# A change to a kernel

A Trainium2 kernel in raw Bass. Each change is traced through the code before it is run; then its result is given, and at the end why.

## The inputs

From the reference program:

~~~python
D_MODEL = 1024
BATCH = 1
SEQ = 512
DEPTH = 1
CHUNK = 64
Q_BLOCK = 128
EPS = 1e-6
SB_HEADS = 8
SB_HEAD_DIM = 64
SB_WIDTH = SB_HEADS * SB_HEAD_DIM
MLA_HEADS = 8
MLA_NOPE_DIM = 64
MLA_ROPE_DIM = 32
MLA_V_DIM = 64
MLA_Q_LORA = 384
MLA_KV_LORA = 256
MLA_QK_DIM = MLA_NOPE_DIM + MLA_ROPE_DIM
MLA_WIDTH = MLA_HEADS * MLA_V_DIM
ROPE_THETA = 10000.0
N_BRANCH = 2
IN_SPLIT_SIZES = (SB_WIDTH, SB_WIDTH, SB_WIDTH, SB_WIDTH,
                  MLA_Q_LORA, MLA_KV_LORA, MLA_ROPE_DIM, MLA_WIDTH,
                  N_BRANCH * D_MODEL)
IN_COLS = sum(IN_SPLIT_SIZES)
DEPTH_2 = 2
N_MIXERS = 2
N_HEADS = 16
HEAD_DIM = D_MODEL // N_HEADS
CONV_WIDTH = 3
D_FF = 4 * D_MODEL
PLE_DIM = 256
N_ATTN = (DEPTH_2 + 1) // 2
N_CONV = DEPTH_2 // 2
RMS_EPS = 1e-6
NEG_INF = -1e30
_drawn_inputs = setup_inputs
def setup_inputs(seed=0):
    out = dict(first_inputs(seed))
    for name, value in second_inputs(seed + 1).items():
        if name != "x":
            out[name + "_2"] = value
    return out
def setup_inputs(seed=0):
    import zlib
    import numpy as np
    out = dict(_drawn_inputs(seed))
    spreads = {}
    factors = {'norm_in_g': 8.0, 'b_gate': 5.283, 'q_norm_g': 8.0, 'kv_norm_g': 8.0, 'norm_f_g': 4.138}
    for name, (base, spread) in spreads.items():
        noise = np.random.default_rng([zlib.crc32(name.encode()), seed]).standard_normal(out[name].shape)
        drawn = base * np.exp(spread * noise) if base else spread * noise
        out[name] = __import__('jax').numpy.asarray(drawn.astype(out[name].dtype))
    for name, factor in factors.items():
        out[name] = (out[name] * factor).astype(out[name].dtype)
    return out
~~~

## The kernel

This version passes the check below. Parts that the changes do not touch are left out, as marked.

~~~python
from contextlib import ExitStack
import concourse.bass as bass
import numpy as np
from concourse import mybir
F32 = mybir.dt.float32
F32R = mybir.dt.float32r
BF16 = mybir.dt.bfloat16
ALU = mybir.AluOpType
ACT = mybir.ActivationFunctionType
AX = mybir.AxisListType.X
P = 128
S = 512
D = 1024
KT = D // P
TT = S // P
HD = 64
# ... lines 17 to 19 left out
ROPE = 32
# ... lines 21 to 25 left out
MASKED = -float(2.0 ** 100)
SOFTPLUS_LINEAR = 20.0
UNIT = 2048
CONST_COLS = dict(ident=128, ones=128, sel=16, rope=S, strict=128, tri=128, negones=128, foxmask=128, sbmask=128,
                  mlarows=2 * S)
# ... lines 31 to 37 stand in the diff
    for name, n in CONST_COLS.items():
        out[name] = slice(at, at + n)
        at += n
    return out, at
def constants():
    cols, width = const_offsets()
    c = np.zeros((P, width), np.float32)
    row, col = np.arange(P)[:, None], np.arange(P)[None, :]
    c[:, cols["ident"]] = np.eye(P)
    c[:, cols["tri"]] = np.where(row >= col, -1.0, 0.0)
    c[:, cols["negones"]] = -1.0
    c[:, cols["ones"]] = 1.0
    c[:, cols["strict"]] = np.where(row < col, 1.0, 0.0)
    c[:, cols["sbmask"]] = np.where(row < col, 0.0, MASKED)
    c[:, cols["foxmask"]] = np.where(col <= row, 0.0, MASKED)
    token = np.arange(S)[None, :]
    tile, second = token // P == np.arange(TT)[:, None], token % P >= CHUNK
    c[0:TT, cols["mlarows"]] = np.concatenate([tile & ~second, np.where(tile & second, MASKED, 0.0)], axis=1)
    for h in range(FOX_HEADS):
        c[h, cols["sel"].start + h] = 1.0
        c[32 + h, cols["sel"].start + h] = 1.0
    half = ROPE // 2
    inv_freq = (np.float32(10000.0) ** (-np.arange(half, dtype=np.float32) / np.float32(half))).astype(np.float32)
    ang = np.arange(S, dtype=np.float32)[None, :] * inv_freq[:, None]
    cos, sin = np.cos(ang), np.sin(ang)
    c[0:64, cols["rope"]] = 1.0
    c[64:96, cols["rope"]] = np.concatenate([cos, cos])
    c[96:128, cols["rope"]] = np.concatenate([-sin, sin])
    return c
SB_Q, SB_K, SB_V, SB_GATE, C_Q = 0, 512, 1024, 1536, 2048
# ... lines 68 to 70 left out
UNIT_GROUPS = [
    ("sb_qk", 4, 2, 1), ("sb_v", 2, 4, 1), ("sb_gate", 2, 2, 1),
# ... lines 73 to 75 left out
    ("o_mla", 2, 4, 1), ("w_out", 4, 2, 1), ("fox_qk", 2, 2, 2), ("fox_v", 3, 4, 1),
    ("fox_qk_next", 5, 2, 2), ("fox_v_last", 1, 2, 1), ("fox_qk_last", 1, 2, 2),
    ("fox_out", 4, 2, 2),
    ("mlp0", 32, 2, 1), ("ple_gate0", 4, 2, 1),
    ("conv_in", 12, 2, 1), ("conv_out", 4, 2, 1),
    ("mlp1", 32, 2, 1), ("ple_gate1", 4, 2, 1),
]
EXTRA_TILES = {"sb_qk": 2 + KT, "fox_v": 1, "fox_out": 2, "mlp0": 4, "ple_gate0": 4, "conv_out": 2, "mlp1": 4,
               "ple_gate1": 4}
FILLERS = ("mlp0", "ple_gate0", "mlp1", "ple_gate1")
# ... lines 86 to 90 left out
        self.landed = []
# ... lines 92 to 105 left out
class Place:
    def __init__(self, tab, name, j, i=0, per=0, passes=1, ahead=0):
        assert per % 2 == 0
        self.tab, self.i, self.per, self.passes = tab, i, per, passes
        self.at = tab.first[name] + j + ahead
        self.slot = self.at % 2
        self.exists = self.at < tab.count
        self.u = self.at + per * i
    def column(self, column, v):
        step = 0
        if self.passes > 1 and self.per:
            step = column[v + self.per] - column[v]
            assert all(column[v + self.per * n] == column[v] + step * n for n in range(self.passes))
        return column[v] + step * self.i
    @property
    def landed(self):
        return self.column(self.tab.landed, self.at)
    @property
    def tile(self):
        return self.column(self.tab.tile, self.at)
    @property
    def bank(self):
        assert self.passes == 1 or not self.per or (self.tab.tile[self.at + self.per] - self.tab.tile[self.at]) % 4 == 0
        return self.tab.tile[self.at] % 4
    @property
    def freed(self):
        if self.at < 2:
            return None
        return self.tab.end[self.at - 2] if self.passes == 1 else self.column(self.tab.tile, self.at - 1)
# ... lines 135 to 137 left out
    def add(self, name, k=1):
        self.n[name] = self.n.get(name, 0) + k
        return self.n[name]
    def __getitem__(self, name):
        return self.n.get(name, 0)
def hybrid_block_kernel(nc, ins, out):
    tab = UnitTable()
    ccols, cwidth = const_offsets()
    ctx = ExitStack()
    with ctx:
        def sb(name, shape, dt=F32):
            return ctx.enter_context(nc.sbuf_tensor(name, shape, dt))
        def sem(name):
            return ctx.enter_context(nc.semaphore(name))
        raw = sb("raw_weights", [P, 2, UNIT])
        wsp = sb("split_weights", [P, 2, 2, UNIT], F32R)
        act_a = sb("act_a", [P, 2, KT, S], F32R)
# ... lines 155 to 167 left out
        tmp = sb("tmp", [P, 4, S])
# ... lines 169 to 177 left out
        banks = [ctx.enter_context(nc.psum_tensor(f"bank{i}", [P, S], F32)) for i in range(8)]
# ... lines 179 to 186 left out
        G_F, G_BGATE, G_Q, G_KV, G_IN = 120, 128, 144, 147, 149
        vec_raw = work[:, 8 * S:8 * S + 3 * P].rearrange("p (a n) -> p a n", a=3)
        def wt(i):
            return work[:, bass.ds(i * S, S)]
        X = 24
        def col(c):
# ... lines 193 to 205 stand in the diff
        const_split = sem("const_split")
        prologue_ready = sem("prologue_ready")
        stash_saved = sem("stash_saved")
        stash_back = sem("stash_back")
        sq_done = sem("sq_done")
# ... lines 211 to 216 left out
        x_ready = sem("x_ready")
        in_hi = sem("in_hi")
        in_ready = sem("in_ready")
# ... lines 220 to 257 left out
        for kind in ("sb", "mla", "fox"):
            ATT[kind] = {n: sem(f"{kind}_{n}") for n in (
# ... lines 260 to 269 left out
        conv_in = by_k(ins["w_conv_in_2"][0])
        def slot_of(s, k, n):
            return raw[:, s, 0:k * n].rearrange("p (k n) -> p k n", k=k)
        def first_bank(tile):
            return banks[4 + tile % 4]
# ... lines 275 to 290 left out
        DVE_FOX = "m0 m1 c0 c1 m2 y0 p0 m3 m4 p1 c2 s2 c3 p2 p3 m5 m6 m7 y1 p4 p5 g0 p6 p7 x0 x1 s3 g1"
        PE_NEAR = "z0 z1 z2 g0 g1 t0 t1 z3 g2 z4 t2 z5 g3 t3 z6 g4 t4 t5 v0 g5 z7 g6 g7 t6 t7 v1"
        ACT_NEAR = "y0 e0 e1 p0 p1 e2 w0 w1 e3 p2 p3 e4 e5 e6 p4 p5 y1 r0 e7 p6 p7 s2 r1"
        DVE_NEAR = "m0 m1 m2 m3 p0 y0 c0 c1 p1 p2 m4 m5 p3 m6 c2 p4 y1 m7 p5 g0 x0 x1 p6 p7 c3 s2 g1"
        PE_LAST = "z0 z1 z2 t0 z3 g0 t1 g1 t2 g2 t3 z4 z5 z6 g3 t4 z7 g4 v0 t5 g5 t6 t7 g6 v1"
        ACT_LAST = "o0 o1 e0 s1 p0 e1 y0 e2 o2 e3 p1 o3 w0 p2 y1 o4 p3 e4 o5 w1 e5 o6 e6 e7 p4 p5 r0 p6 p7 r1"
        DVE_LAST = "m0 o0 m1 m2 o1 p0 m3 s1 o2 y0 p1 o3 c0 p2 m4 o4 y1 p3 o5 m5 c1 m6 m7 c2 c3 p4 p5 o6 g0 p6 p7 g1"
        ACT_MLA_LAST = "e0 e1 y1 p0 e2 p1 w0 e3 p2 p3 w1 e4 e5 p4 o0 e6 p5 o1 e7 p6 r0 p7 o2 r1"
        DVE_MLA_LAST = "m0 m1 m2 m3 p0 p1 p2 m4 p3 m5 c0 c1 c2 y1 m6 p4 c3 m7 p5 o0 p6 g0 o1 p7 x0 x1 o2 g1"
# ... lines 300 to 309 left out
        def steps(order):
            return [(w[0], int(w[1:])) for w in order.split()]
        TILES = {"sb": dict(q=0, k=4, v=8, gate=12), "mla": dict(q=8, k=16, v=28, gate=24), "fox": dict(q=0, k=8, v=16)}
# ... lines 313 to 315 left out
        SCALE = {"sb": HD ** -0.5, "fox": HD ** -0.5, "mla": QK ** -0.5}
        def both_parts(hh, second):
            if hh:
                rows = act_b[:, :, 4:6, :]
                return rows[:, :, 0, :] if second == 2 else act_b[:, :, :, :].rearrange("p a k n -> p (a k) n")[:, 4:14:9, :]
# ... lines 321 to 325 left out
        def halves(hh):
            return slice(hh * HD, (hh + 1) * HD), slice((1 - hh) * HD, (2 - hh) * HD)
# ... lines 328 to 334 left out
        def projection_raw(following):
            at = 18 if following.startswith("mlp") else 8
            return work[:, at * S:(at + 2) * S]
        def projection(hl):
            return head_v[:, hl, :, :, :].rearrange("p a k n -> p (a k n)")
        def output_tile(kind, i):
            return wt(TILES[kind]["k"] + 2 * i if kind == "mla" else TILES[kind]["q"] + i)
# ... lines 342 to 352 stand in the diff
        BOTH = 5
        FIRST_UNITS = [(u, k) for k in range(BOTH) for u in (0, 1)] + [(u, k) for u in (0, 1) for k in range(BOTH, KT)]
        SUM_BEFORE = (1, KT - 2)
        SCALED = 4
        OUT_X, OUT_E, EG = 8, X, 16
        def token_major(at):
            return work[:, at * S:(at + KT) * S].rearrange("p (a n) -> p a n", a=TT)
        def valid(kt):
            return slice(kt * P, S)
        def stick_hi(act, A, h, r, offset):
# ... lines 363 to 368 left out
            nc.scalar.activation(act_b[:, 0, kt, valid(kt)], tmp[:, kt, valid(kt)], ACT.Copy).then_inc(A["part_hi"], 1)
        @block.sync
        def _(sp):
            def load(pl, dst, src, first=True):
                if first and pl.at >= 2:
                    sp.wait_ge(w_split, pl.u - 1)
                    sp.nop(nofuse=True)
                sp.dma_start(dst, src).then_inc(raw_landed[pl.slot], 16)
            def loop(name, passes, per, source, k=KT, n=256):
                with sp.Fori(0, passes) as i:
                    for j in range(per):
                        pl = Place(tab, name, j, i, per, passes)
                        load(pl, slot_of(pl.slot, k, n), source(i, j))
# ... lines 382 to 405 stand in the diff
                .then_inc(late_landed, 16)
            row = 0
            for name, n in (("norm_f_g", 8), ("b_gate", 16), ("q_norm_g", 3), ("kv_norm_g", 2)):
                v = ins[name] if name == "norm_f_g" else ins[name][0]
                sp.dma_start(vec_raw[row:row + n, 1, :], rows(v, n)).then_inc(late_landed, 16)
# ... lines 411 to 414 left out
            sp.dma_start(wf_raw[:, :].rearrange("p (k n) -> p k n", k=KT),
                         attn_in[:, :, 3 * D:3 * D + FOX_HEADS]).then_inc(late_landed, 16)
            with sp.Fori(1, 2) as i:
                for j in range(2):
                    pl = Place(tab, "sb_qk", j, i, 2, 2)
                    sp.wait_ge(w_split, pl.u - 1)
                    sp.nop(nofuse=True)
                    sp.dma_start(slot_of(pl.slot, KT, 256), w_in_cols(SB_Q)(i, j)).then_inc(raw_landed[pl.slot], 16)
            sp.wait_ge(in_ready, KT)
            sp.dma_start(x_stash, work[:, X * S:(X + KT) * S]).then_inc(stash_saved, 16)
            loop("sb_v", 1, 2, w_in_cols(SB_V))
            loop("sb_gate", 1, 2, w_in_cols(SB_GATE))
            loop("gate0", 2, 2, w_in_cols(GATES))
            for name, c in (("mla_gate", MLA_GATE), ("c_qkv", C_Q)):
                for j in range(2):
                    pl = Place(tab, name, j)
                    load(pl, slot_of(pl.slot, KT, 256), w_in[:, :, c + 256 * j:c + 256 * j + 256])
            pl = Place(tab, "c_rope", 0)
            load(pl, slot_of(pl.slot, KT, 160), w_in[:, :, C_Q + 512:MLA_GATE])
            o_sb = by_k(ins["w_o_sb"][0])
            for j in range(2):
                pl = Place(tab, "o_sb", j)
                load(pl, slot_of(pl.slot, 4, 512), o_sb[:, :, 512 * j:512 * j + 512])
# ... lines 438 to 447 left out
            for j in range(2):
                pl = Place(tab, "q_up", j)
                for h in range(4):
                    src = q_up[:, :, QK * (4 * j + h):QK * (4 * j + h + 1)]
                    dst = raw[:, pl.slot, 0:3 * 512].rearrange("p (k h n) -> p k h n", k=3, h=4)[:, :, h, :]
                    if h == 0:
                        load(pl, dst[:, :, 0:96], src)
                    else:
                        load(pl, dst[:, :, 0:96], src, first=False)
# ... lines 457 to 476 left out
            for j in range(4):
                if j == 2:
                    sp.wait_ge(ATT["mla"]["o_ready"], MLA_HEADS // 2)
                    sp.dma_start(work[:, X * S:(X + KT) * S], x_stash).then_inc(stash_back, 16)
# ... lines 481 to 524 left out
            def load_out(pl, j):
                for part in range(2):
                    rows = slice(4 * part, 4 * part + 4)
# ... lines 528 to 553 left out
            sp.wait_ge(x_ready, 2 * KT)
            load_projection("ple_gate0", 0, 1)
            embed_gate(0)
            sp.wait_ge(x_ready, 3 * KT)
            embedding(1)
            def conv_source(i, j):
                part, half = j % 3, j // 3
                return conv_in[:, :, bass.ds((D, 2 * D, 0)[part] + 512 * i + 256 * half, 256)]
            loop("conv_in", 2, 6, conv_source)
            conv_out = by_k(ins["w_conv_out_2"][0])
            loop("conv_out", 2, 2, lambda i, j: conv_out[:, :, bass.ds(512 * i + 256 * j, 256)])
            load_projection("mlp1", 1, 0)
            mlp(1)
            sp.wait_ge(x_ready, 5 * KT)
            load_projection("ple_gate1", 1, 1)
            embed_gate(1)
            for a in range(TT):
                for half in range(2):
                    cols = slice(half * D // 2, (half + 1) * D // 2)
                    sp.wait_ge(out_tile, 2 * a + half + 1)
                    sp.dma_start(out[0, a * P:(a + 1) * P, cols], token_major(OUT_X)[:, a, cols]).then_inc(out_saved, 16)
            sp.wait_ge(out_saved, 16 * 2 * TT)
        @block.tensor
        def _(pe):
            n = Steps()
            def weights(pl, hl, a, b):
                return wsp[:, pl.slot, hl, a:b]
# ... lines 581 to 585 left out
            def three(dst, w, a, first, last, done=None):
# ... lines 587 to 589 left out
                if done is not None:
                    mm.then_inc(done, 1)
            def unit(pl, k_tiles, width, m_tiles, x, ready=None, by_tile=False, start=0, whole=None, first_m=0):
                pe.wait_ge(w_split, pl.u + 1)
                end = whole or k_tiles
                order = [(k, m) for k in range(start, k_tiles) for m in range(first_m, m_tiles)]
                if by_tile:
                    order.sort(key=lambda km: km[1])
                for k, m in order:
                    if ready and m == 0:
                        pe.wait_ge(ready[0], ready[1] + k + 1)
                    if k == 0:
                        empty(pl.tile, m)
                    c = k * width + m * P
                    three(bank(pl, m)[:, :], [weights(pl, hl, c, c + P) for hl in (0, 1)],
# ... lines 605 to 619 stand in the diff
                            pe.wait_ge(in_ready, ready + k + 1)
                        first_tiles(pl, k)
            def first_tiles(pl, k):
                for m in range(2):
                    c = k * 256 + m * P
                    three(bank(pl, m)[:, :], [weights(pl, hl, c, c + P) for hl in (0, 1)],
                          [from_a(hl, k) for hl in (0, 1)], k == 0, k == KT - 1, tile_done if k == KT - 1 else None)
            def first_units(name, ready):
                units = [Place(tab, name, u) for u in (0, 1)]
                halved = HALVED[name]
                halves = n.add("halves", len(halved))
                for u, k in FIRST_UNITS:
# ... lines 632 to 634 left out
                    if k == 0 and u in halved:
                        pe.wait_ge(half_split, halves if u == 0 else halves - len(halved) + 1)
                    if k == (KT // 2 if u in halved else 0):
# ... lines 638 to 641 left out
                    if u == 0:
                        pe.wait_ge(in_ready, ready + k + 1)
                    first_tiles(pl, k)
            def beside(pl, share, read=None, ready=None, dst=banks[6:]):
                if share == 0:
                    pe.wait_ge(w_split, pl.u + 1)
                    pe.wait_ge(tile_read, pl.tile if read is None else read)
                if ready:
                    pe.wait_ge(ready, share + 1)
                for m in range(2):
                    c = share * 256 + m * P
                    three(dst[m][:, :], [weights(pl, hl, c, c + P) for hl in (0, 1)],
                          [from_a(hl, share) for hl in (0, 1)], share == 0, share == KT - 1,
                          tile_done if share == KT - 1 else None)
            def unit_tokens(pl, k_tiles, x, cols, rhs):
                pe.wait_ge(w_split, pl.u + 1)
                for a in range(TT):
                    empty(pl.tile, a)
                    for k in range(k_tiles):
                        three(bank(pl, a)[:, 0:cols], [x(hl, k)[:, a * P:(a + 1) * P] for hl in (0, 1)],
                              [rhs(hl, k) for hl in (0, 1)], k == 0, k == k_tiles - 1,
                              tile_done if k == k_tiles - 1 else None)
            def from_a(hl, k):
                return act_a[:, hl, k, :]
# ... lines 666 to 695 left out
            def turn_rstd():
                pe.wait_ge(rstd_ready, n["stat"])
                for a in range(TT):
                    mm = nc.tensor.matmul(banks[7][:, a:a + 1], rstd[0:1, a * P:(a + 1) * P], ones[0:1, 0:1],
                                          start=a == 0, stop=a == TT - 1)
# ... lines 701 to 719 stand in the diff
                    nc.tensor.transpose(first_bank(tile + 1 + KT)[:, 120:149], vec_raw[0:29, 1, :], ident[0:29, 0:29])\
                        .then_inc(tile_done, 1)
            opening_units("sb_qk", 0, turn_between)
            project("sb_qk", 2, from_a, first=1)
            turn_rstd()
# ... lines 725 to 733 left out
            with pe.Fori(0, SB_HEADS // 2) as i:
                for hh in range(2):
# ... lines 736 to 739 left out
                    for kt in reversed(range(TT)):
                        c = min(kt * P, S - 2 * P)
                        for part in (2, 3):
                            mm = nc.tensor.matmul(banks[kt][:, c:S], qk(part)[:, kt * P:(kt + 1) * P], qk(0)[:, c:S],
                                                  start=part == 2, stop=part == 3)
# ... lines 745 to 797 left out
            def softmax_attention(kind, heads):
                A = ATT[kind]
                def scores(i, s):
# ... lines 801 to 808 left out
                    cols = max((j + 1) * P, 2 * P)
                    dst = score_bank(s)[:, 0:cols]
                    def part(a, b, rows, first=False, last=False):
                        return nc.tensor.matmul(dst, qk(a)[0:rows, j * P:(j + 1) * P], qk(b)[0:rows, 0:cols],
                                                start=first, stop=last)
                    if kind == "mla":
                        part(0, 2, QK + TT, first=True)
                        part(0, 3, QK)
                        part(1, 2, QK, last=True).then_inc(A["scores"], 1)
# ... lines 818 to 853 left out
                def beside_values(pl, share):
# ... lines 855 to 857 left out
                    a, half = divmod(share, 2)
# ... lines 859 to 892 left out
            def mixer_out(name, layer, x, ready):
                def turn_p():
                    pe.wait_ge(p_landed, 16 * (layer + 1))
                    for k in range(2):
# ... lines 897 to 900 left out
                        tr.then_inc(tile_done, 1)
# ... lines 902 to 918 left out
            def embed_project(following, layer):
# ... lines 920 to 922 left out
                pe.wait_ge(proj_split, FILLERS.index(following) + 1)
# ... lines 924 to 949 left out
            def embed_gate(layer):
# ... lines 951 to 959 left out
                def turn_x(tiles):
                    for _ in range(tiles):
                        turn_out(X + next(x_tiles))
# ... lines 963 to 989 left out
            def token_statistics(before_last):
# ... lines 991 to 993 left out
                for part, squares in enumerate((ssum[:, :], sq[:, done % 2, :], sq[:, (done - 1) % 2, :])):
                    if part == 2:
                        before_last()
                    if part:
                        pe.wait_ge(sq_done, done - 2 + part)
                    for a in range(TT):
                        mm = nc.tensor.matmul(banks[7][:, a:a + 1], squares[:, a * P:(a + 1) * P], ones[:, 0:1],
                                              start=part == 0 and a == 0, stop=part == 2 and a == TT - 1)
# ... lines 1002 to 1005 left out
            first_units("conv_in", n.add("in", KT) - KT)
            for j in range(2, 12):
                unit(Place(tab, "conv_in", j), KT, 256, 2, from_a)
# ... lines 1009 to 1012 left out
        def _(act):
# ... lines 1014 to 1016 left out
            def split(pl):
                if not pl.exists:
                    return
                act.wait_ge(raw_landed[pl.slot], pl.landed)
                if pl.freed is not None:
                    act.wait_ge(tile_done, pl.freed)
                nc.scalar.activation(wsp[:, pl.slot, 0, :], raw[:, pl.slot, :], ACT.Copy)\
                    .then_inc(w_hi, 1)
            def split_share(pl, share, begun):
                if share == 0:
                    act.wait_ge(raw_landed[pl.slot], pl.landed)
                    act.wait_ge(tile_done, pl.freed)
                cols = slice(share * UNIT // 2, (share + 1) * UNIT // 2)
                nc.scalar.activation(wsp[:, pl.slot, 0, cols], raw[:, pl.slot, cols], ACT.Copy)\
                    .then_inc(w_hi if share else begun, 1)
            def split_half(name, j, half):
# ... lines 1033 to 1039 stand in the diff
                    act.wait_ge(tile_done, pl.freed)
                nc.scalar.activation(wsp[:, pl.slot, 0, cols], raw[:, pl.slot, cols], ACT.Copy)\
                    .then_inc(w_hi if half else half_hi, 1)
            def ahead(name, j, i=0, per=0, passes=1):
                split(Place(tab, name, j, i, per, passes, ahead=1))
            def square(src, k, parity):
                if not isinstance(k, int) or k >= 2:
                    act.wait_ge(sq_added, n["added"] + k - 1)
                nc.scalar.activation(sq[:, parity, :], src, ACT.Square).then_inc(sq_done, 1)
            def squared(tiles, last=False):
                n.add("added", tiles - last)
                n.add("squares", tiles)
            def norm_input(gain, order, following=None, meanwhile=None):
# ... lines 1053 to 1062 stand in the diff
                        square(wt(X + k), k, (n["squares"] + k) % 2)
                    elif what == "v":
                        split_half(following, k, 0)
                    elif what == "w":
                        if k in HALVED[following]:
                            split_half(following, k, 1)
                    elif meanwhile:
# ... lines 1070 to 1077 stand in the diff
                act.wait_ge(ln_done, n["stat"])
                nc.scalar.activation(dst, dst, ACT.Exp, scale=-0.5).then_inc(rstd_ready, 1)
            def squares_of(name, tiles_at, following=None, split_before=-1):
                for j in range(4):
                    if j == 2 and following in FILLERS:
                        split_projection(following)
                    if split_before > 0 and j == 0:
                        ahead(name, 1)
                    elif j > split_before:
                        ahead(name, j)
                    pl = Place(tab, name, j)
                    for m in range(2):
                        act.wait_ge(tile_read, pl.tile + m + 1)
                        k = 2 * j + m
                        square(wt(tiles_at + k), k, (n["squares"] + k) % 2)
# ... lines 1093 to 1101 stand in the diff
                ahead("sb_qk", j)
            for j in range(2):
                ahead("sb_v", j)
            def stage(kind, i, hh, first=False, copies=False):
                A = ATT[kind]
# ... lines 1107 to 1110 left out
                scale = SCALE[kind]
                own, other = (slice(0, QK), None) if kind == "mla" else halves(hh)
                nc.scalar.activation(qk(0)[own, :], q, ACT.Copy, scale=scale).then_inc(A["stage_hi"], 1)
                nc.scalar.activation(qk(2)[own, :], k, ACT.Copy).then_inc(A["stage_hi"], 1)
                if kind == "sb":
                    nc.scalar.activation(qk(2)[other, :], k, ACT.Copy).then_inc(A["stage_hi"], 1)
                    stage_values(kind, i, hh, A["stage_hi"], first)
                if copies:
                    nc.scalar.activation(qk(0)[other, :], q, ACT.Copy, scale=scale).then_inc(halves_copied[hh], 8)
                    nc.scalar.activation(qk(3)[other, :], k, ACT.Copy).then_inc(halves_copied[hh], 8)
            def stage_values(kind, i, hh, hi_done, first=False):
                if not first:
                    act.wait_ge(ATT[kind]["out"], FREE + 2 * i + hh - 1)
                nc.scalar.activation(head_v[:, hh, 0, :, 0:HD], head_values(kind, i, hh), ACT.Copy).then_inc(hi_done, 1)
# ... lines 1125 to 1164 left out
            def output_hi(kind, k):
# ... lines 1166 to 1169 left out
                nc.scalar.activation(out_parts(kind, 0, k), output_tile(kind, k), ACT.Copy).then_inc(ATT[kind]["o_hi"], 1)
# ... lines 1171 to 1180 left out
            def latent_hi(k):
                act.wait_ge(c_normed, k + 1)
                dst = act_b[:, 0, k, :] if k < 3 else head_qk[:, k - 3, :]
                nc.scalar.activation(dst, wt(LATENTS[k]), ACT.Copy).then_inc(c_hi, 1)
# ... lines 1185 to 1205 left out
            for m in range(TT + MLA_HEADS):
                act.wait_ge(tile_done, pl.tile + m + 1)
# ... lines 1208 to 1212 left out
                nc.scalar.activation(dst, src, ACT.Copy).then_inc(tile_read, 1)
# ... lines 1214 to 1219 left out
            def softmax_attention(kind, heads):
# ... lines 1221 to 1226 left out
                def invert_sums(i, hh):
# ... lines 1228 to 1231 left out
                    nc.scalar.activation(sum_inverse(hh), sum_inverse(hh), ACT.Exp, scale=-1.0).then_inc(A["sum_inverse"], 1)
                def turned_hi(i, s):
# ... lines 1234 to 1238 left out
                    nc.scalar.activation(act_b[:, 0, 0:j + 1, j * P:(j + 1) * P], src, ACT.Copy).then_inc(A["pt_hi"], 1)
# ... lines 1240 to 1277 left out
            for k in range(KT):
# ... lines 1279 to 1281 left out
                nc.scalar.activation(act_a[:, 0, k, :], wt(Y_SB + k), ACT.Copy).then_inc(merged_hi, 1)
# ... lines 1283 to 1294 left out
            nc.scalar.activation(decay_hi[:, :], tmp[0:FOX_HEADS, 2, :], ACT.Copy).then_inc(forget_log, 1)
# ... lines 1296 to 1303 left out
            def split_projection(following):
                f = FILLERS.index(following)
                act.wait_ge(proj_landed, 16 * (f + 1))
                if f:
                    act.wait_ge(tile_done, tab.extra[FILLERS[f - 1]] + 4)
                nc.scalar.activation(projection(0), projection_raw(following), ACT.Copy).then_inc(proj_hi, 1)
            def embed_out(following, j, m):
                tile = tab.extra[following] + m
                act.wait_ge(tile_done, tile + 1)
                nc.scalar.activation(wt(4 * j + m), banks[tile % 4][:, :], ACT.Copy).then_inc(tile_read, 1)
            def mixer_end(name, layer):
                for k in range(2):
                    act.wait_ge(tile_read, tab.extra[name] + k + 1)
                    nc.scalar.activation(head_qk[:, k, :], tmp[:, k, :], ACT.Copy).then_inc(p_split, 1)
# ... lines 1318 to 1359 left out
            def embed_gate(layer):
# ... lines 1361 to 1418 left out
                nc.scalar.activation(rstd_tok[:, :], rstd_tok[:, :], ACT.Exp, scale=-0.5).then_inc(rstd_ready, 1)
# ... lines 1420 to 1423 left out
            for j in range(12):
# ... lines 1425 to 1429 left out
                if j % 3 == 2:
                    for m in range(2):
                        k = 2 * (j // 3) + m
                        act.wait_ge(conv_y, k + 1)
                        nc.scalar.activation(act_b[:, 0, k, :], tmp[:, 2 + m, :], ACT.Copy).then_inc(conv_hi, 1)
# ... lines 1435 to 1438 left out
        def _(dve):
# ... lines 1440 to 1450 left out
            def split_share(pl, share, begun):
# ... lines 1452 to 1455 left out
                cols = slice(share * UNIT // 4, (share + 1) * UNIT // 4)
# ... lines 1457 to 1460 left out
            def split_half(name, j, half):
                pl = Place(tab, name, j)
                cols = slice(half * UNIT // 2, (half + 1) * UNIT // 2)
                dve.wait_ge(*((w_hi, pl.u + 1) if half else (half_hi, n.add("halves"))))
                V.tensor_tensor(wsp[:, pl.slot, 1, cols], raw[:, pl.slot, cols], wsp[:, pl.slot, 0, cols].bitcast(F32),
                                ALU.subtract).then_inc(w_split if half else half_split, 1)
# ... lines 1467 to 1471 left out
            def done(pl, m=0):
                dve.wait_ge(tile_done, pl.tile + m + 1)
# ... lines 1474 to 1478 left out
            def low(dst, src, hi, sem_, scale=None):
                if scale is None:
                    V.tensor_tensor(dst, src, hi.bitcast(F32), ALU.subtract).then_inc(sem_, 1)
                else:
                    V.scalar_tensor_tensor(out=dst, in0=src, scalar=scale, in1=hi.bitcast(F32), op0=ALU.mult,
                                           op1=ALU.subtract).then_inc(sem_, 1)
            def input_lo(k, gain):
                dve.wait_ge(in_hi, n["in"] + k + 1)
                low(act_a[:, 1, k, :], wt(X + k), act_a[:, 0, k, :], in_ready, col(gain + k))
            def add_normed(tiles_at, gain, next_gain, following):
                wait_rstd()
                def scale(k):
                    V.scalar_tensor_tensor(out=banks[SCALED + k % 2][:, :], in0=wt(tiles_at + k), scalar=col(gain + k),
                                           in1=banks[7][:, :], op0=ALU.mult, op1=ALU.mult).then_inc(out_scaled, 1)
                def add(k):
                    dve.wait_ge(out_scaled, n["scaled"] + k + 1)
                    V.tensor_tensor(wt(X + k), banks[SCALED + k % 2][:, :], wt(X + k), ALU.add).then_inc(x_ready, 1)
                for what, k in steps(NORM_ORDER):
                    if what == "l":
                        input_lo(k, next_gain)
                    elif what != "w":
                        {"m": scale, "a": add}[what](k)
                    elif k in HALVED[following]:
                        split_half(following, k, 1)
# ... lines 1503 to 1520 left out
                    c = at * S + a * width + 256 * j
                    V.tensor_scalar(work[:, bass.ds(c + 256 * per * i, 256)], done(pl, a)[:, 0:256],
                                    rstd_tok[:, a:a + 1], None, ALU.mult).then_inc(tile_read, 1)
            def turned_rstd():
# ... lines 1525 to 1530 stand in the diff
                V.memset(free_mark[:, mark:mark + 1], 0.0).then_inc(ATT[kind][what], FREE)
            tile = tab.extra["sb_qk"]
            dve.wait_ge(tile_done, tile + 1)
            V.tensor_copy(gains[:, G_IN:G_IN + 8], first_bank(tile)[:, 0:8]).then_inc(tile_read, 1)
# ... lines 1535 to 1545 stand in the diff
            dve.wait_ge(tile_done, tile + KT + 1)
            V.tensor_copy(gains[:, 0:149], first_bank(tile + KT)[:, 0:149]).then_inc(tile_read, 1)
            dve.wait_ge(late_landed, 16 * LATE_LOADS)
            for dst, src in ((identb[:, :], ident), (trir[:, :], rest["tri"]), (negonesr[:, :], rest["negones"]),
                             (maskb[:, 0, :], rest["foxmask"]), (maskb[:, 1, :], rest["sbmask"]),
# ... lines 1551 to 1555 left out
            low(wf_flat[:, 1, :], wf_raw[:, :], wf_flat[:, 0, :], const_split)
            third_after_norm("sb_qk")
            wait_rstd()
            pl = Place(tab, "sb_qk", 0)
            for m in range(2):
                scaled(wt(m), pl, m)
            pl = Place(tab, "sb_qk", 1)
            for m in range(2):
                scaled(wt(2 + m), pl, m)
            project("sb_qk", 2, 0, first=1)
# ... lines 1566 to 1571 left out
            def stage(kind, i, hh):
# ... lines 1573 to 1576 left out
                own, other = (slice(0, QK), None) if kind == "mla" else halves(hh)
# ... lines 1578 to 1580 left out
                low(q_lo, q, qk(0)[own, :], A["staged"], SCALE[kind])
                dve.wait_ge(A["stage_hi"], before + 2)
                low(k_lo, k, qk(2)[own, :], A["staged"])
                if kind == "sb":
                    values_lo(kind, i, hh, A["stage_hi"], before + HI_STEPS[kind], A["staged"])
            def values_lo(kind, i, hh, hi_done, count, lo_done):
                dve.wait_ge(hi_done, count)
                low(head_v[:, hh, 1, :, 0:HD], head_values(kind, i, hh), head_v[:, hh, 0, :, 0:HD], lo_done)
            def rest_halves(part, value, which):
                for hh in range(2):
                    V.memset(qk_parts("sb", hh)(part)[halves(hh)[which], :].bitcast(F32), value)
# ... lines 1592 to 1607 left out
            def beside_out(dst, pl, m):
                dve.wait_ge(tile_done, pl.tile + m + 1)
                V.tensor_tensor(dst, banks[6 + m][:, :], rstd[:, :], ALU.mult).then_inc(tile_read, 1)
            def gather(kind, i, hh):
                A = ATT[kind]
                dve.wait_ge(A["out"], FREE + 2 * i + hh + 1)
                rows = slice(hh * HD, (hh + 1) * HD)
# ... lines 1615 to 1622 left out
                else:
                    V.tensor_tensor(dst, src, wt(TILES[kind]["gate"] + i)[rows, :], ALU.mult).then_inc(A["gathered"], 1)
# ... lines 1625 to 1711 left out
            for j in range(2):
# ... lines 1713 to 1715 left out
                for m in range(4):
                    dst = wt(TILES["mla"]["q"] + 4 * j + m)
                    bank, part = done(pl, m), tmp[64:96, m % 2, :]
# ... lines 1719 to 1721 left out
                    V.tensor_tensor(part, bank[96:128, :], rope[96:128, :], ALU.mult).then_inc(tile_read, 1)
                    if j == 1 and m == 0:
                        ahead("q_up", 1)
            def softmax_attention(kind, heads):
# ... lines 1726 to 1742 left out
                def values_beside_out(here, m):
                    dve.wait_ge(tile_done, here.tile + m + 1)
# ... lines 1745 to 1816 left out
            for what, k in steps(FINAL_ORDER):
                if what == "m":
                    V.scalar_tensor_tensor(out=wt(X + k), in0=wt(X + k), scalar=col(G_F + k), in1=banks[7][:, :],
                                           op0=ALU.mult, op1=ALU.mult).then_inc(x_ready, 1)
                elif what == "l":
                    dve.wait_ge(x_ready, k + 1)
# ... lines 1823 to 1833 left out
            dve.wait_ge(tile_done, tile + 1)
# ... lines 1835 to 1858 left out
            def split_projection(following):
                dve.wait_ge(proj_hi, FILLERS.index(following) + 1)
                low(projection(1), projection_raw(following), projection(0), proj_split)
            def mixer_end(name, layer):
                tile = tab.extra[name]
                for k in range(2):
                    dve.wait_ge(tile_done, tile + k + 1)
# ... lines 1866 to 1870 left out
                for j in range(4):
# ... lines 1872 to 1876 left out
                    for m in range(2):
                        if layer == 0 and j == 0:
                            dve.wait_ge(tile_done, pl.tile + m + 1)
# ... lines 1880 to 1928 left out
            def embed_gate(layer):
                name = f"ple_gate{layer}"
                for j in range(4):
# ... lines 1932 to 1941 left out
                    for m in range(2):
# ... lines 1943 to 1947 left out
                        if layer == 1:
                            dve.wait_ge(gated, KT + k + 1)
                            V.tensor_scalar(wt(EG + k), wt(k), col(G_NORM2 + 48 + 40 + k), None, ALU.mult).then_inc(gained, 1)
# ... lines 1951 to 1968 left out
            for j in range(12):
# ... lines 1970 to 1975 left out
                part, pair = j % 3, j // 3
# ... lines 1977 to 2016 left out
        def _(pool):
# ... lines 2018 to 2024 left out
                def add(k, parity):
                    pool.wait_ge(sq_done, done + k + 1)
                    nc.gpsimd.tensor_tensor(ssum[:, :], ssum[:, :], sq[:, parity, :], ALU.add).then_inc(sq_added, 1)
                    pool.wait_ge(sq_added, added + k + 1)
# ... lines 2029 to 2050 left out
            for h in range(MLA_HEADS):
                pl = Place(tab, "q_up", h // 4)
                q, part = wt(TILES["mla"]["q"] + h)[64:96, :], tmp[64:96, h % 2, :]
                pool.wait_ge(q_scaled, h + 1)
                pool.wait_ge(tile_read, pl.tile + h % 4 + 1)
                nc.gpsimd.tensor_tensor(q, q, part, ALU.add).then_inc(q_rotated, 1)
# ... lines 2057 to 2083 left out
~~~

## The check

Each version is built for the chip and then run in the instruction-level simulator with its race detector on. The run must end, and the outputs must be finite and agree with the reference within bounds. A version can fail by a data race, a semaphore race, a deadlock, NaN or inf, wrong values, a read of memory that it has not written, or a refusal by the build. The simulator fills memory that was never written with NaN and refuses most reads of bytes that still belong to an earlier tile.

## Change 1, to the kernel above

~~~diff
--- before.py
+++ after.py
@@ -31,7 +31,7 @@
 KEPT = 128 + 128 + 16 + S + 128
 CONST_LOADS = 2
 LATE_LOADS = 10
-X_CHUNKS = 4
+X_CHUNKS = (0, 1, 2, 3, 4, 6, 8)
 CONST_SPLITS = 8
 def const_offsets():
     at, out = 0, {}
@@ -193,13 +193,16 @@
             return gains[:, bass.ds(c, 1)]
         const_landed = sem("const_landed")
         late_landed = sem("late_landed")
-        x_landed = [sem(f"x_landed{i}") for i in range(X_CHUNKS)]
+        x_landed = [sem(f"x_landed{i}") for i in range(len(X_CHUNKS) - 1)]
         raw_landed = [sem("raw_landed0"), sem("raw_landed1")]
-        half_landed = [sem("half_landed0"), sem("half_landed1")]
+        half_landed = sem("half_landed")
+        quarter_landed = [sem("quarter_landed0"), sem("quarter_landed1")]
         w_hi = sem("w_hi")
         w_split = sem("w_split")
         half_hi = sem("half_hi")
         half_split = sem("half_split")
+        quarter_hi = sem("quarter_hi")
+        quarter_split = sem("quarter_split")
         out_scaled = sem("out_scaled")
         tile_done = sem("tile_done")
         tile_read = sem("tile_read")
@@ -342,11 +345,12 @@
         UPPER = (6, 7, 4, 5)
         def out_parts(kind, hl, k):
             return act_a[:, hl, k, :] if kind == "fox" else act_b[:, hl, UPPER[k], :]
-        FIRST_ORDER = "v0 h0 h1 v1 q0 q1 h2 h3 w0 q2 q3 h4 w1 h5 q4 h6 q5 h7 q6 q7"
-        FIRST_LO_ORDER = "e0 e1 v0 l0 l1 e2 e3 l2 l3 v1 e4 e5 w0 l4 e6 l5 w1 e7 l6 l7"
+        FIRST_ORDER = "h0 u0 h1 u1 h2 h3 v1 q0 q1 w0 q2 h4 h5 q3 h6 h7 w1 q4 q5 q6 q7"
+        FIRST_LO_ORDER = "l0 u0 l1 u1 e0 l2 e1 l3 v1 e2 e3 w0 l4 e4 l5 e5 l6 e6 l7 e7 w1"
+        WARM = tmp[:, 0, 0:2 * P]
         FOX_ORDER = "h0 h1 q0 h2 w1 q1 h3 q2 h4 q3 h5 q4 h6 q5 h7 q6 q7"
         HI_ORDER = "e0 h0 e1 e2 h1 e3 q0 h2 q1 w1 h3 q2 q3 h4 q4 h5 q5 h6 q6 h7 q7"
-        HALVED = {"sb_qk": (0, 1), "fox_qk": (1,), "mlp0": (1,), "ple_gate0": (1,), "conv_in": (1,), "mlp1": (1,),
+        HALVED = {"sb_qk": (1,), "fox_qk": (1,), "mlp0": (1,), "ple_gate0": (1,), "conv_in": (1,), "mlp1": (1,),
                   "ple_gate1": (1,)}
         NORM_ORDER = "m0 a0 m1 l0 a1 m2 l1 a2 m3 l2 a3 w1 m4 l3 a4 m5 l4 a5 m6 l5 a6 m7 l6 a7 l7"
         FINAL_ORDER = "m0 m1 l0 m2 l1 m3 l2 w1 m4 l3 m5 l4 m6 l5 m7 l6 l7"
@@ -382,24 +386,27 @@
             x_in = ins["x"][0].rearrange("(a p) n -> p a n", p=P)
             x_raw = work[:, 0:TT * D].rearrange("p (a n) -> p a n", a=TT)
             def load_x(c):
-                cols = slice(c * D // X_CHUNKS, (c + 1) * D // X_CHUNKS)
+                cols = slice(X_CHUNKS[c] * P, X_CHUNKS[c + 1] * P)
                 sp.dma_start(x_raw[:, :, cols], x_in[:, :, cols]).then_inc(x_landed[c], 16)
             at = ccols["ident"]
             sp.dma_start(consts[:, at], ins["consts"][:, at]).then_inc(const_landed, 16)
             def rows(v, n):
                 return v.rearrange("(k p) -> k p", p=P)[0:n, :]
             sp.dma_start(vec_raw[0:8, 2, :], rows(ins["norm_in_g"][0], 8)).then_inc(const_landed, 16)
-            load_x(0)
             def w_in_cols(c):
                 return lambda i, j: w_in[:, :, bass.ds(c + 512 * i + 256 * j, 256)]
-            half_rows = [slice(half * KT // 2, (half + 1) * KT // 2) for half in range(2)]
+            def load_rows(j, rows, landed):
+                sp.dma_start(slot_of(j, KT, 256)[:, rows, :], w_in_cols(SB_Q)(0, j)[:, rows, :]).then_inc(landed, 16)
+            for quarter in range(2):
+                load_x(quarter)
+                load_rows(0, slice(2 * quarter, 2 * quarter + 2), quarter_landed[quarter])
+            load_x(2)
+            load_x(3)
+            load_rows(1, slice(0, KT // 2), half_landed)
             for j in range(2):
-                sp.dma_start(slot_of(j, KT, 256)[:, half_rows[0], :], w_in_cols(SB_Q)(0, j)[:, half_rows[0], :])\
-                    .then_inc(half_landed[j], 16)
-            load_x(1)
-            for j in range(2):
-                load(Place(tab, "sb_qk", j), slot_of(j, KT, 256)[:, half_rows[1], :], w_in_cols(SB_Q)(0, j)[:, half_rows[1], :])
-                load_x(2 + j)
+                load_x(4 + j)
+                upper = slice(KT // 2, KT)
+                load(Place(tab, "sb_qk", j), slot_of(j, KT, 256)[:, upper, :], w_in_cols(SB_Q)(0, j)[:, upper, :])
             sp.dma_start(vec_raw[0:96, 0, :], ins["norm_g_2"].rearrange("l n (k p) -> (l n k) p", p=P))\
                 .then_inc(late_landed, 16)
             sp.dma_start(vec_raw[96:120, 0, :], ins["conv_w_2"][0].rearrange("j (k p) -> (j k) p", p=P))\
@@ -605,15 +612,16 @@
                           [x(hl, k) for hl in (0, 1)], k == 0, k == end - 1, tile_done if k == end - 1 else None)
             def opening_units(name, ready, between):
                 a, b = (Place(tab, name, u) for u in (0, 1))
-                halved = HALVED[name]
-                halves = n.add("halves", len(halved))
+                halves = n.add("halves", len(HALVED[name]))
                 for part, (pl, half) in enumerate(((a, 0), (b, 0), (a, 1), (b, 1))):
-                    between(part)
-                    if part in halved:
-                        pe.wait_ge(half_split, halves - len(halved) + part + 1)
-                    elif not half or part - 2 in halved:
+                    if part == 1:
+                        pe.wait_ge(half_split, halves)
+                    elif half:
                         pe.wait_ge(w_split, pl.u + 1)
                     for k in range(half * KT // 2, (half + 1) * KT // 2):
+                        between(part, k)
+                        if part == 0 and k % 2 == 0:
+                            pe.wait_ge(quarter_split, k // 2 + 1)
                         if part == 3 and k == KT // 2 + 1:
                             statistics(KT)
                         if pl is a:
@@ -701,19 +709,33 @@
                 mm.then_inc(rstd_turned, 1)
                 n.add("turned")
             tile = tab.extra["sb_qk"]
+            def keep_busy(times):
+                for _ in range(times):
+                    nc.tensor.matmul(banks[3][:, 0:2 * P], WARM[:, 0:P], WARM, start=True, stop=True)
+            pe.wait_ge(prologue_ready, 1)
+            keep_busy(6)
             pe.wait_ge(const_landed, 16 * CONST_LOADS)
             nc.tensor.transpose(first_bank(tile)[:, 0:8], vec_raw[0:8, 2, :], ident[0:8, 0:8]).then_inc(tile_done, 1)
             def turn_x(tiles):
                 for k in tiles:
-                    pe.wait_ge(x_landed[k * X_CHUNKS // KT], 16)
+                    pe.wait_ge(x_landed[sum(k >= c for c in X_CHUNKS) - 1], 16)
                     empty(tile + 1 + k)
                     for a in range(TT):
                         tr = nc.tensor.transpose(first_bank(tile + 1 + k)[:, a * P:(a + 1) * P],
                                                  work[:, a * D + k * P:a * D + (k + 1) * P], ident)
                     tr.then_inc(tile_done, 1)
-            def turn_between(part):
-                turn_x((range(0, 4), range(4, KT), (), ())[part])
-                if part == 2:
+            def turn_between(part, k):
+                if part == 0 and k == 0:
+                    keep_busy(1)
+                    turn_x((0,))
+                    keep_busy(4)
+                    turn_x((1,))
+                    keep_busy(2)
+                elif part == 0 and k == 1:
+                    turn_x((2, 3))
+                elif part == 1 and k == 0:
+                    turn_x(range(4, KT))
+                elif part == 2 and k == KT // 2:
                     pe.wait_ge(late_landed, 16 * LATE_LOADS)
                     empty(tile + 1 + KT)
                     nc.tensor.transpose(first_bank(tile + 1 + KT)[:, 0:120], vec_raw[0:120, 0, :], ident[0:120, 0:120])
@@ -1033,7 +1055,7 @@
                 pl = Place(tab, name, j)
                 cols = slice(half * UNIT // 2, (half + 1) * UNIT // 2)
                 if name == "sb_qk" and half == 0:
-                    act.wait_ge(half_landed[pl.slot], 16)
+                    act.wait_ge(half_landed, 16)
                 else:
                     act.wait_ge(raw_landed[pl.slot], pl.landed)
                 if pl.freed is not None:
@@ -1053,10 +1075,7 @@
                 base, x0 = n["in"], n["x"]
                 for what, k in steps(order):
                     if what == "h":
-                        if order is FIRST_ORDER:
-                            act.wait_ge(tile_read, 1 + k + 1)
-                        else:
-                            act.wait_ge(x_ready, x0 + k + 1)
+                        act.wait_ge(x_ready, x0 + k + 1)
                         nc.scalar.activation(act_a[:, 0, k, :], wt(X + k), ACT.Copy, scale=col(gain + k))\
                             .then_inc(in_hi, 1)
                     elif what == "q":
@@ -1070,8 +1089,25 @@
                         meanwhile(k)
                 n.add("in", KT)
                 squared(KT)
-                if order is not FIRST_ORDER:
-                    n.add("x", KT)
+                n.add("x", KT)
+            def first_input():
+                for what, k in steps(FIRST_ORDER):
+                    if what == "h":
+                        act.wait_ge(tile_done, 1 + k + 1)
+                        act.wait_ge(tile_read, 1)
+                        nc.scalar.activation(act_a[:, 0, k, :], first_bank(1 + k)[:, :], ACT.Copy, scale=col(G_IN + k))\
+                            .then_inc(in_hi, 1)
+                    elif what == "q":
+                        act.wait_ge(tile_read, 1 + k + 1)
+                        square(wt(X + k), k, k % 2)
+                    elif what == "u":
+                        act.wait_ge(quarter_landed[k], 16)
+                        cols = slice(k * UNIT // 4, (k + 1) * UNIT // 4)
+                        nc.scalar.activation(wsp[:, 0, 0, cols], raw[:, 0, cols], ACT.Copy).then_inc(quarter_hi, 1)
+                    else:
+                        split_half("sb_qk", k, "vw".index(what))
+                n.add("in", KT)
+                squared(KT)
             def make_rstd(dst, width):
                 act.wait_ge(stat_done, n.add("stat"))
                 nc.scalar.activation(dst, banks[7][:, :], ACT.Ln, bias=eps[:, :], scale=1.0 / width).then_inc(ln_done, 1)
@@ -1093,9 +1129,8 @@
                 squared(KT, last=True)
                 split_half(following, 1, 0)
             table("natural_log_exp_and_others")
-            act.wait_ge(prologue_ready, 1)
-            act.wait_ge(tile_read, 1)
-            norm_input(G_IN, FIRST_ORDER, following="sb_qk")
+            act.wait_ge(prologue_ready, 2)
+            first_input()
             ahead("sb_qk", 1)
             make_rstd(rstd[:, :], D)
             for j in range(2, 4):
@@ -1525,6 +1560,7 @@
                 dve.wait_ge(rstd_turned, n.add("turned"))
                 V.tensor_copy(rstd_tok[:, :], banks[7][:, 0:TT]).then_inc(rstd_tok_ready, 1)
                 dve.wait_ge(rstd_tok_ready, n["turned"])
+            V.memset(WARM, 0.0).then_inc(prologue_ready, 1)
             V.memset(eps[:, :], EPS).then_inc(prologue_ready, 1)
             marks = [(kind, what) for kind in ATT for what in STARTS_FREE[kind]]
             for mark, (kind, what) in enumerate(marks):
@@ -1535,11 +1571,14 @@
             tile += 1
             for what, k in steps(FIRST_LO_ORDER):
                 if what == "e":
-                    dve.wait_ge(tile_done, tile + k + 1)
                     V.tensor_copy(wt(X + k), first_bank(tile + k)[:, :]).then_inc(tile_read, 1)
                 elif what == "l":
-                    dve.wait_ge(tile_read, tile + k + 1)
-                    input_lo(k, G_IN)
+                    dve.wait_ge(in_hi, k + 1)
+                    low(act_a[:, 1, k, :], first_bank(tile + k)[:, :], act_a[:, 0, k, :], in_ready, col(G_IN + k))
+                elif what == "u":
+                    dve.wait_ge(quarter_hi, k + 1)
+                    cols = slice(k * UNIT // 4, (k + 1) * UNIT // 4)
+                    low(wsp[:, 0, 1, cols], raw[:, 0, cols], wsp[:, 0, 0, cols], quarter_split)
                 else:
                     split_half("sb_qk", k, "vw".index(what))
             n.add("in", KT)
~~~

### Trace

1. The hunks, in order.
- `X_CHUNKS` becomes boundaries, giving six x loads.
- Semaphores: six `x_landed`, one `half_landed`, two `quarter_landed`, plus `quarter_hi` and `quarter_split`.
- New `FIRST_ORDER` and `FIRST_LO_ORDER`; `WARM` views `tmp`; `HALVED["sb_qk"]` becomes (1,).
- SP: slot 0 rows 0-3 load as two quarters, slot 1 rows 0-3 as a half, the upper halves under `raw_landed`.
- PE: `opening_units` waits and calls `between(part, k)` per k; `keep_busy` writes bank 3; `turn_x` is spread out.
- ACT: `first_input` reads the transposes from PSUM; the prologue wait becomes 2.
- DVE: memset of `WARM`; lows read PSUM; copies `e` lose their `tile_done` wait; new `u` steps.

2. Chunk indices. `x_landed[sum(k >= c for c in X_CHUNKS) - 1]` gives k=0→0, 3→3, 4→4, 5→4, 6→5, 7→5. `load_x(4)` covers columns 512-767 and `load_x(5)` 768-1023, which are k=4,5 and 6,7. Each of the six semaphores has one DMA and a wait for 16. The indices agree.

3. Weight pieces. A slot holds 8 rows of 256. Quarter 0 is rows 0-1, columns 0-511, and quarter 1 is columns 512-1023; the ACT and DVE slice `k * UNIT // 4` matches. Slot 1's first half is columns 0-1023. Each upper half is columns 1024-2047 and raises `raw_landed` of its slot once by 16, as before. PE waits `quarter_split` ≥ 1 at k=0 and ≥ 2 at k=2, each before that quarter's first use. No unsplit column is read.

4. Half counts. PE does `n.add("halves", 1)`, giving 1. DVE's `v1` waits `half_hi` ≥ 1, and ACT's only sb_qk half-0 step is `v1`, which waits `half_landed` ≥ 16. At the next halved unit both sides reach 2. For `w`: ACT `w0` then `w1` bring `w_hi` to 1 and 2; DVE `w0`, `w1` bring `w_split` to 1 and 2; PE parts 2 and 3 wait 1 and 2. The counts agree.

5. Does ACT read the right transpose? `first_bank(1 + k)` and `tile_done` ≥ k+2 take the extra base as 0. The old ACT wait `tile_read, 1 + k + 1` took the same base against DVE's copies, and Place tiles count after these extras. Tile 0 is in bank 4, k=0,1,2 in banks 5,6,7, k=3 in 4, k=4,5,6 in 5,6,7, k=7 in 4, and the vector transpose (tile 9) in 5. PE's first increments come in exactly that order: the unit's own `tile_done` falls at k=7 of part 2, after the vector transpose at k=4. The gains are guarded by `tile_read` ≥ 1.

6. Do ACT and DVE meet in one bank? `h_k` raises `in_hi`, and DVE's `l_k` waits `in_hi` ≥ k+1. The DVE string is l0 u0 l1 u1 e0 l2 e1 l3 v1 e2 e3 w0 l4 e4 l5 e5 l6 e6 l7 e7 w1. Each `e_k` stands after `l_k`, so its removed wait is implied by that `in_hi` wait. The Trainium skill says even read with read in one bank and quadrant collides; here ACT has completed its read first.

7. Can PE overwrite a bank still read? The body of `empty` is left out; its use implies waiting for the read of the tile four earlier. k=4 into bank 5 then needs `tile_read` ≥ 2, which is `e0`, itself after `h0` and `l0`. k=7 into bank 4 needs `e3`; tile 9 into bank 5 needs `e4`. The `e` steps keep ascending order, so `tile_read` is k+2 after `e_k`. All readers of the old tile stand before that increment.

8. Statistics write bank 7 at part 3, k=5. Bank 7 last held k=6, read by `h6`, `l6`, `e6`. Part 2 needs `in_ready` 8, hence `l7`, and `e6` precedes `l7` on DVE. Part 3 also needs `w_split` 2, and `w1` follows `e7`. That is closed.

9. Does the reordering cycle? PE transposes k=0,1 with no DVE result beyond `prologue_ready` and `empty`, then waits `quarter_split` ≥ 1. ACT `h0 u0 h1 u1` needs only those transposes, the gains and DMAs; DVE `l0 u0 l1` follows. At k=1 PE transposes 2 and 3, of which tile 4 needs `tile_read` 1. `in_ready` 3 needs `h2`, then `l2`, after `e0`. Part 1 waits `half_split`, where `v1` follows `h3` on ACT and `l3` on DVE. PE then transposes 4-7, needing `e0` to `e3`, all issued before DVE's `w0`. ACT `q0 q1` need `e0 e1`; `w0` needs only its DMA; `q2` needs `e2`; then `h4 h5`. `q3` needs `e3`. `h6 h7` need transposes PE has issued. `w1` precedes `q4`, whose `e4` follows `l4`. Part 2's vector transpose needs `e4` and the late loads. No cycle appears.

10. `keep_busy` writes bank 3 columns 0-255 with `start=True`. Its last call is before part 0's first `first_tiles` matmul, so a unit using bank 3 starts later with `k == 0`, clearing and overwriting. PE alone touches the bank then, and matmuls complete in program order by the Trainium skill. `WARM[:, 0:P]` stationary and 256 moving columns in fp32 are legal.

11. Who writes `WARM`? DVE's memset is its first prologue step and raises `prologue_ready` to 1; PE waits 1. `eps` brings it to 2, and ACT now waits 2. Both increments are DVE's in order, so 1 means the memset. Later `tmp` writers seen come behind PE `tile_done` increments after the warm matmuls. Whether a left-out view of `tmp` receives a late DMA (`rest`, `wf_raw`) is not printed; the printed staging views `vec_raw` and `x_raw` lie in `work`.

12. Counters. `first_input` adds `in` by 8 and squares by 8 but not `x`; `norm_input` now always adds `x`, equal to the old branch. Parity `k % 2` matches a start of 0. DVE `low` with a scale takes one PSUM tensor and one SBUF tensor, within the rule of one PSUM input. `l0`'s gain was written before `h0` could pass `tile_read` 1, so the same-engine read is ordered too. `x_raw` (columns 0-4095) and wt(24..31) stay disjoint.

13. Weighing: no fault found. The riskiest new access is the double PSUM read of each transposed tile, closed by `dve.wait_ge(in_hi, k + 1)` with `e_k` after `l_k`. What remains is the unseen layout behind `tmp` and the body of `empty`. The forecast is a pass.

Verdict before the run: it passes the check (chance of passing: 83 in 100).

### Result

The version passed the check. It also gave the right result on a Trainium2 chip.

## Why change 1 passed

A near version failed with a semaphore race:

~~~text
SemaphoreRace: Activation (I-8662) waits for semaphore $110 half_landed0 >= 16, which can be met by SP (I-55) (incremented it to 16) and also by SP (I-57) (incremented it to 32): on hardware the wait may pass after either.
~~~

From that version to this one:

~~~diff
--- before.py
+++ after.py
@@ -196,5 +196,6 @@
         x_landed = [sem(f"x_landed{i}") for i in range(len(X_CHUNKS) - 1)]
         raw_landed = [sem("raw_landed0"), sem("raw_landed1")]
-        half_landed = [sem("half_landed0"), sem("half_landed1")]
+        half_landed = sem("half_landed")
+        quarter_landed = [sem("quarter_landed0"), sem("quarter_landed1")]
         w_hi = sem("w_hi")
         w_split = sem("w_split")
@@ -395,12 +396,12 @@
             def w_in_cols(c):
                 return lambda i, j: w_in[:, :, bass.ds(c + 512 * i + 256 * j, 256)]
-            def load_rows(j, rows):
-                sp.dma_start(slot_of(j, KT, 256)[:, rows, :], w_in_cols(SB_Q)(0, j)[:, rows, :]).then_inc(half_landed[j], 16)
+            def load_rows(j, rows, landed):
+                sp.dma_start(slot_of(j, KT, 256)[:, rows, :], w_in_cols(SB_Q)(0, j)[:, rows, :]).then_inc(landed, 16)
             for quarter in range(2):
                 load_x(quarter)
-                load_rows(0, slice(2 * quarter, 2 * quarter + 2))
+                load_rows(0, slice(2 * quarter, 2 * quarter + 2), quarter_landed[quarter])
             load_x(2)
             load_x(3)
-            load_rows(1, slice(0, KT // 2))
+            load_rows(1, slice(0, KT // 2), half_landed)
             for j in range(2):
                 load_x(4 + j)
@@ -1055,5 +1056,5 @@
                 cols = slice(half * UNIT // 2, (half + 1) * UNIT // 2)
                 if name == "sb_qk" and half == 0:
-                    act.wait_ge(half_landed[pl.slot], 16)
+                    act.wait_ge(half_landed, 16)
                 else:
                     act.wait_ge(raw_landed[pl.slot], pl.landed)
@@ -1101,5 +1102,5 @@
                         square(wt(X + k), k, k % 2)
                     elif what == "u":
-                        act.wait_ge(half_landed[0], 16 * (k + 1))
+                        act.wait_ge(quarter_landed[k], 16)
                         cols = slice(k * UNIT // 4, (k + 1) * UNIT // 4)
                         nc.scalar.activation(wsp[:, 0, 0, cols], raw[:, 0, cols], ACT.Copy).then_inc(quarter_hi, 1)
~~~

The place where it could most easily have broken is the weight loading into slot 0. Two DMAs now fill rows 0-1 and rows 2-3, and ACT starts on the first quarter while the second may still be in flight. The version holds because `load_rows` passes `quarter_landed[quarter]`: each semaphore has one DMA, and `act.wait_ge(quarter_landed[k], 16)` can be met only by that DMA.

In the near version both quarters raised `half_landed[0]` and ACT waited `16 * (k + 1)`. The message names that: the wait for `half_landed0 >= 16` can be met by SP (I-55), which takes it to 16, or by SP (I-57), which takes it to 32. The rule deciding the case is the message's. The Trainium skill's DMA page gives the cause: a DMA's increment of 16 is counted by engines that finish independently, so two DMAs in flight on one semaphore can fill the count before the first has landed, and each in-flight slot needs its own semaphore. ACT could then convert weights that had not arrived; that harm was not run. `half_landed` now serves only slot 1's single first-half DMA, and each `raw_landed` slot gets one upper-half DMA here.

The trace in hindsight. The forecast was right. Step 3 carries the deciding place, but it checks columns and `quarter_split`, and never asks which increments could meet the wait on `quarter_landed`. Step 2 made that check for `x_landed` only. Step 13 instead ranks the double PSUM read as riskiest, and `dve.wait_ge(in_hi, k + 1)` does close it. Steps 7, 9 and 11 rest partly on left-out lines, the body of `empty` and the users of `tmp`; the pass in the simulator and the right result on the chip leave no sign of a fault there.

To carry over. When one load is split into several DMAs so that a reader can start on the first piece, list which DMAs raise each semaphore waited on, and check that a wait for one piece cannot be met by increments of another piece in flight.
